# A change to a kernel

A Trainium2 kernel in raw Bass. Each change is traced through the code before it is run; then its result is given, and at the end why.

## The inputs

From the reference program:

~~~python
D_MODEL = 1024
BATCH = 1
SEQ = 512
DEPTH = 2
N_META = 16
NORM_EPS = 1e-6
SSM_D_INNER = 2 * D_MODEL
SSM_HEAD_DIM = 64
SSM_HEADS = SSM_D_INNER // SSM_HEAD_DIM
SSM_GROUPS = 4
SSM_HEADS_PER_GROUP = SSM_HEADS // SSM_GROUPS
SSM_STATE = 128
SSM_CONV = 4
SSM_CHUNK = 256
SSM_CONV_DIM = SSM_D_INNER + 2 * SSM_GROUPS * SSM_STATE
SSM_IN_DIM = SSM_D_INNER + SSM_CONV_DIM + SSM_HEADS
SB_HEAD_DIM = 64
SB_HEADS = D_MODEL // SB_HEAD_DIM
SB_WIDTH = SB_HEADS * SB_HEAD_DIM
SB_Q_BLOCK = 128
D_FF = 256 * ((8 * D_MODEL // 3 + 255) // 256)
FFN_CONV = 3
HEAD_DIM = 64
FOX_HEADS = 8
RET_HEADS = 8
FOX_WIDTH = FOX_HEADS * HEAD_DIM
RET_WIDTH = RET_HEADS * HEAD_DIM
EVEN_MIX_WIDTH = FOX_WIDTH + RET_WIDTH
FOX_Q_BLOCK = 128
RET_CHUNK = 128
EVEN_SIZES = (FOX_WIDTH, FOX_WIDTH, FOX_WIDTH, FOX_HEADS, RET_WIDTH, RET_WIDTH, RET_WIDTH, EVEN_MIX_WIDTH)
EVEN_IN = sum(EVEN_SIZES)
EVEN_SPLITS = tuple(int(v) for v in np.cumsum(EVEN_SIZES)[:-1])
NSA_HEADS = 16
def setup_inputs(seed=0):
    out = dict(first_inputs(seed))
    for name, value in second_inputs(seed + 1).items():
        if name != "x":
            out[name + "_2"] = value
    return out
def setup_inputs(seed=0):
    import zlib
    import numpy as np
    out = dict(_drawn_inputs(seed))
    spreads = {}
    factors = {'kv_norm': 4.857,
     'sb_norm': 8.0,
     'ffn_norm': 2.926,
     'ffn_conv_b': 2.876,
     'even_b_f_2': 42.352,
     'even_gn_g_2': 2.894,
     'odd_norm_g_2': 3.478,
     'odd_b_gate_2': 7.019,
     'odd_pe_k_2': 8.0,
     'odd_pe_v_2': 3.523}
    for name, (base, spread) in spreads.items():
        noise = np.random.default_rng([zlib.crc32(name.encode()), seed]).standard_normal(out[name].shape)
        drawn = base * np.exp(spread * noise) if base else spread * noise
        out[name] = jnp.asarray(drawn.astype(out[name].dtype))
    for name, factor in factors.items():
        out[name] = (out[name] * factor).astype(out[name].dtype)
    return out
~~~

## The kernel

This version passes the check below. Parts that the changes do not touch are left out, as marked.

~~~python
from contextlib import ExitStack
import numpy as np
import concourse.bass as bass
from concourse import mybir
F32 = mybir.dt.float32
ACT = mybir.ActivationFunctionType
ALU = mybir.AluOpType
AX = mybir.AxisListType
P = 128
D = 1024
KD = D // P
META = 16
S = 512
L = META + S
LH = L // 2
SKIP = META - 2
L1 = L - SKIP
BANK = 512
# ... lines 19 to 21 left out
GROUPS = 4
# ... lines 23 to 32 left out
RETH = 8
# ... lines 34 to 63 left out
def ssd_order():
    def projections(g):
        return [("B", g, 0), ("C", g, 0)] + [("x", g, j) for j in range(4)]
    def through(g, tiles):
        out = [("carry", g, 0)]
        then = [("z", g + 1, 0), ("bt", g + 1, 0)] if g + 1 < GROUPS else []
# ... lines 70 to 119 left out
STREAM = [("ssd", len(SSD_UNITS)), ("ffn0a", 11), ("down0a", 8), ("ffn0b", 11), ("down0b", 8),
# ... lines 121 to 123 left out
          ("ev_z", 4), ("eout", 4),
          ("od_q", 4), ("od_kc", 1), ("od_vc", 1), ("od_ks", 1), ("od_kw", 1), ("od_vs", 1),
          ("od_vw", 1), ("od_z", 4), ("ck", 2), ("cv", 2), ("oout", 4)]
TILES = [("ssd", len(SSD_M)), ("ffn0a", 22), ("down0a", 8), ("ffn0b", 22), ("down0b", 8),
# ... lines 128 to 130 left out
         ("ev_z", 6), ("eout", 8),
# ... lines 132 to 139 left out
MIX = [(kind, t, part) for t in range(RETH // 2)
# ... lines 141 to 169 left out
def build(nc, x_in, stream, down, params_in, tables_in, out):
    ctx = ExitStack()
    with ctx:
        def sb(name, shape):
            return ctx.enter_context(nc.sbuf_tensor(name, shape, F32))
# ... lines 175 to 182 left out
        def sem(name):
            if name not in sems:
                sems[name] = ctx.enter_context(nc.semaphore(name))
            return sems[name]
# ... lines 187 to 189 left out
        uT, uT_at = sb_at("uT", [P, KD, L])
        sq = sb("sq", [P, 2, L])
# ... lines 192 to 202 left out
        PD = ctx.enter_context(nc.psum_tensor("PD", [P, 2, BANK], F32))
        def prm(name, rows=P):
            at, n = PARAMS[name]
            return par[0:rows, at:at + n]
# ... lines 207 to 223 left out
        round_over("uT", uT_at, 0, KD * L)
# ... lines 225 to 229 left out
        def r32(ap, first=None):
            for at, cols, t in rounded[ap.tensor.name]:
                if at == first or first is None and at <= ap.offset < at + cols:
                    return bass.AP(tensor=t, offset=ap.offset - at if at else ap.offset,
                                   ap=((cols, P),) + tuple(ap.ap)[1:])
        def split(ap, first=None):
            return r32(ap, first).bitcast(F32)
# ... lines 237 to 240 left out
        yh, yl = (arena[:, n * KD * S:(n + 1) * KD * S].rearrange("p (k l) -> p k l", k=KD) for n in range(2))
# ... lines 242 to 265 left out
        PD_flat = PD[:, :, :].rearrange("p a b -> p (a b)")
# ... lines 267 to 333 left out
        def y_high(g):
# ... lines 335 to 347 left out
        def decays(e):
            return ssd["Dm"][:, e % 4, :] if e % 4 < 2 else sq[:, e % 4 - 2, 0:512]
# ... lines 350 to 353 left out
        def sb_z(u, e):
            return [PC[:, e, 0:432], PS[e][:, 0:416], PS[e][:, BANK:2 * BANK]][u % 3]
        def sb_out(j):
            return PD[:, :, :].rearrange("p a b -> p (a b)")[:, 2 * BANK - L:2 * BANK]
        vT = arena[:, sbm["W"].offset:sbm["W"].offset + KD * L].rearrange("p (k l) -> p k l", k=KD)
# ... lines 359 to 367 stand in the diff
            kind, _, part = MIX[n]
            ret = kind == "ret"
            tiles = ([(0, 0)], [(1, 0), (3, 384)], [(2, 0)]) if ret else ([(3, 0)], [(2, 0), (0, 384)], [(1, 0)])
            return [(a, at, S - P * a if ret else P * (a + 1)) for a, at in tiles[part]]
        def mix_x_of(n):
# ... lines 373 to 387 left out
        uT_flat = uT[:, :, :].rearrange("p k l -> p (k l)")
        od_table = uT_flat[:, 0:4 * S].rearrange("p (n e c) -> p n e c", n=2, e=2)
        def od_table_of(t, e):
            return od_table[:, t % 2, e, :] if t else sq[:, e, 0:S]
# ... lines 392 to 402 left out
        uv = uT[:, :, 0:S]
# ... lines 404 to 416 left out
        def _(sp):
            def load_stage(stage, n, first_unit=0):
# ... lines 419 to 422 left out
                def load(it, r, first):
                    if in_run:
                        h = H0[stage] + r
                        slot, ready = raw_slot(h), raw_ready[h % HS]
                        if run_start and first and r < HS:
                            sp.wait_ge(ps_full, M0[stage])
                        elif not first or h >= HS:
                            done, value = rest_done(h - 2)
                            sp.wait_ge(done, value if first else it * R + value)
                    else:
# ... lines 433 to 435 left out
                        if not first:
                            sp.wait_ge(ps_full, it * per + used_up(U0[stage] + r) - per)
                        elif stage == "ck":
                            done, value = rest_done(H0["od_z"] + 2 + r)
                            sp.wait_ge(done, value)
                        elif stage == "cv":
                            sp.wait_ge(ps_full, M0["ck"] + r)
                        elif before in RUN_OF:
                            sp.wait_ge(ps_full, M0[stage])
                        elif n_ >= R:
                            sp.wait_ge(ps_full, used_up(U0[stage] + r - R))
                    sp.dma_start(slot[:, 0:width],
                                 src[bass.ds(it * R + src0 + r, 1), :, :].rearrange("a p n -> (a p) n")
                                 ).then_inc(ready, 16)
                if stage == "ssd":
                    load(0, 1, True)
                    sp.dma_start(par[:, PAR_A:], params_in[:, PAR_A:]).then_inc(sem("loaded_b"), 16)
# ... lines 453 to 456 left out
                if full > 1:
                    with sp.Fori(1, full) as it:
# ... lines 459 to 464 left out
            def stage_start(stage):
                at = names.index(stage)
                return names[at - 1] if at else stage
            sp.dma_start(par[:, 0:PAR_A], params_in[:, 0:PAR_A]).then_inc(loaded, 16)
            sp.dma_start(raw_slot(0), stream[0:1, :, :].rearrange("a p n -> (a p) n")).then_inc(raw_ready[0], 16)
# ... lines 470 to 489 stand in the diff
                            sp.wait_ge(h_upd, H_BASE["even"] + KD)
                        sp.dma_start(ev["decay"].rearrange("p a b -> p (a b)"), tables_in[:, at:at + 2 * S]
                                     ).then_inc(sem("decay_in"), 16)
                if stage == "eout":
                    load_stage("eout", 4, 2)
                if stage == "od_vw":
                    load_stage("od_z", 1)
                    sp.wait_ge(sem("pad2"), 1)
                    for which, (raw, moved) in enumerate((("kc", 1), ("vc", 1), ("ks", 0), ("kw", 0))):
                        sp.wait_ge(sem("odk_full"), 2 * which + 2)
                        for gg in range(NG):
                            src = odr[raw][DH * (gg % 2):DH * (gg % 2) + DH, gg // 2, :]
                            if moved:
                                dst = od["A2"][:, which, gg, :, :].rearrange("p j c -> p (j c)")
                                w = CB + 2
                                sp.dma_start(dst[0:DH, :], src).then_inc(sem("dup"), 16)
                                sp.dma_start(dst[DH:P, 0:15 * w], src[:, w:16 * w]).then_inc(sem("dup"), 16)
                                sp.dma_start(dst[DH:P, 15 * w:15 * w + CB], src[:, 1:1 + CB]).then_inc(sem("dup"), 16)
                            else:
                                dst = od["ksd" if raw == "ks" else "kwd"][:, gg, :]
                                sp.dma_start(dst[0:DH, :], src).then_inc(sem("dup"), 16)
                                sp.dma_start(dst[DH:P, :], src).then_inc(sem("dup"), 16)
                if stage == "od_z":
                    sp.wait_ge(sem("dup"), 16 * 10 * NG)
                    at, n = TABLES["cmp_bias"]
                    sp.dma_start(od["cmp_bias"].rearrange("p a b -> p (a b)"), tables_in[:, at:at + n]
                                 ).then_inc(sem("loaded_b"), 16)
            for k in range(0, KD, 2):
                sp.wait_ge(sem("out_full"), k + 2)
                sp.dma_start(out.rearrange("p (k l) -> p k l", k=KD)[:, k:k + 2, :], uv[:, k:k + 2, :]).then_inc(stored, 16)
            sp.wait_ge(stored, 16 * KD // 2)
        @block.tensor
        def _(pe):
# ... lines 523 to 527 left out
            def stats(name, width, tokens=False):
# ... lines 529 to 532 left out
                busy({"ffn0": 3, "ffn1": 4, "even": 4, "odd": 4}.get(name, 0), PD[:, 0, :])
                pe.wait_ge(sem("total_full"), NORM[name] + 1)
                if name == "even":
                    mm(PC[:, 1, 0:S], ones, sq[:, 1, 0:S], start=True, stop=True)
                for a, b in pieces(width):
                    last = mm(pc[:, v0 + a:v0 + b], ones, sd[:, a:b], start=True, stop=True)
                if tokens:
                    for t, at in enumerate(range(0, width, P)):
                        n = min(P, width - at)
                        last = mm(PD[0:n, 0, t:t + 1], sd[:, at:at + n], ones[:, 0:1], start=True, stop=True)
                last.then_inc(sem("sum_done"), 1)
            def three(out_, a, ah, b, bh, start, stop):
                mm(out_, r32(ah), r32(bh), start=start, stop=False)
                mm(out_, r32(ah), r32(b), start=False, stop=False)
                return mm(out_, r32(a), r32(bh), start=False, stop=stop)
# ... lines 548 to 586 left out
            def sel(g, e):
                h = HPG * g + e
                return pick[0:96, h:h + 1].to_broadcast([96, P])
# ... lines 590 to 594 left out
            def pe_step(what, g, j):
# ... lines 596 to 612 left out
                elif what in ("B", "C", "x", "z"):
# ... lines 614 to 618 left out
                    project("ssd", 0, 1, M, unit, KD, mcol, uT, uh, first).then_inc(ps_full, 1)
                elif what == "s":
# ... lines 621 to 623 left out
                    project("ssd", 0, 1, M, unit, 4, P * (j % 4), x_of(g), y_high(g),
# ... lines 625 to 706 left out
            def ffn_pe(i):
                n = ffn_width(i)
                for half, part in enumerate("ab"):
                    if half == 0:
                        project_units(f"ffn{i}{part}", range(FIRST), uT[:, :, 0:n], uh[:, :, 0:n],
# ... lines 712 to 848 left out
            def late_gate(stage, m):
                if m == 0:
                    unit_ready(stage, 0, 3)
                project(stage, 0, 2 * R, 6 + m, 3, KD, m * P, uv, uhs, tile=PD[:, m, :]).then_inc(sem("late_z"), 1)
# ... lines 853 to 885 left out
            def fox_outputs(n):
# ... lines 887 to 890 left out
                if part == 0 and t:
                    pe.wait_ge(sem("y_raw"), 2 * t - 1)
# ... lines 893 to 912 left out
            def group_mean(t):
                pe.wait_ge(sem("go_full"), t + 1)
                mm(PD[:, 1, :], ev["mean"], ev["go"], start=True, stop=True).then_inc(sem("gm_full"), 1)
            late_gate("ev_z", 0)
            pe.wait_ge(sem("ev_full"), 9)
# ... lines 918 to 923 left out
            pe.wait_ge(sem("zs_full"), 8)
# ... lines 925 to 936 left out
            project_units("eout", 4, yl, yh, (sem("y_full"), [2 * k if k < 4 else 2 * k - 7 for k in range(KD)]))
# ... lines 938 to 963 left out
            def compressed():
# ... lines 965 to 970 left out
                pe.wait_ge(sem("zs_full"), 15)
# ... lines 972 to 1018 left out
            def odd_outputs(n):
# ... lines 1020 to 1022 left out
                if n == 0:
                    pe.wait_ge(sem("od_full"), 5)
                    pe.wait_ge(sem("zs_full"), 16)
# ... lines 1026 to 1058 left out
            project_units("oout", 4, yl, yh, (sem("y_full"), 8))
            stats("last", S)
        @block.scalar
        def _(act):
            A = nc.scalar.activation
            act.wait_ge(loaded, 16)
            def hand_over(name, h, k, high=None):
                width = h.shape[2]
                act.wait_ge(h_upd, H_BASE[name] + k + 1)
                if high is not None:
                    A(r32(high[:, k, 0:width]), h[:, k, :], ACT.Copy, scale=gain_of(name, k)).then_inc(sem("uh_full"), 1)
# ... lines 1070 to 1075 left out
                else:
                    if k >= 2:
                        act.wait_ge(sem("sq_seen"), SQ_BASE[name] + k - 1)
                    A(sq[:, k % 2, 0:width], h[:, k, :], ACT.Square).then_inc(sq_full, 1)
            def deviation(name, width, tokens=False):
# ... lines 1081 to 1094 left out
                if tokens:
                    full = width // P
                    A(rstd_t[:, 0:full], PD[:, 0, 0:full], ACT.Sqrt, bias=bias, scale=1.0 / D)
                    if width % P:
                        n = width % P
                        A(rstd_t[0:n, full:full + 1], PD[0:n, 0, full:full + 1], ACT.Sqrt, bias=bias[0:n], scale=1.0 / D)
                if name == "even":
                    A(sq[:, 1, 0:S], PC[:, 1, 0:S], ACT.Sqrt, bias=prm("eps"), scale=1.0 / D)
                signal(act, sd_full)
            def high_part(stage, it, r):
# ... lines 1105 to 1111 left out
                if real in WEIGHT_GAIN:
                    for k in range(KD):
                        cols = slice(256 * k, 256 * k + 256)
                        last = A(r32(high_slot(h)[:, cols]), raw_slot(h)[:, cols], ACT.Copy,
                                 scale=prm(WEIGHT_GAIN[real])[:, k:k + 1])
                    last.then_inc(sem("high_full"), 1)
                else:
                    A(r32(high_slot(h)[:, 0:width]), raw_slot(h)[:, 0:width], ACT.Copy).then_inc(sem("high_full"), 1)
# ... lines 1120 to 1124 left out
            def high_piece(h, n):
# ... lines 1126 to 1128 left out
                last = A(r32(high_slot(h)[:, cut]), raw_slot(h)[:, cut], ACT.Copy)
                if n == PIECES - 1:
                    last.then_inc(sem("high_full"), 1)
            def watch(stage, n_tiles, per_unit, each=None):
                for r in range(n_tiles // per_unit):
                    tile_wait(act, stage, 0, n_tiles, (r + 1) * per_unit - 1)
                    high_next(stage, 0, r)
                    if each:
                        for j in range(r * per_unit, (r + 1) * per_unit):
                            each(j)
            high_part("ssd", 0, 0)
            for k in range(KD):
                if k % 2 == 0:
                    act.wait_ge(sem(f"x_in{k // 2}"), 16)
                A(r32(uh[:, k, :]), hT[:, k, :], ACT.Copy, scale=prm("ssd_norm")[:, k:k + 1]).then_inc(sem("uh0_full"), 1)
                if k >= 2:
                    act.wait_ge(sem("sum_seen"), k - 1)
                A(sq[:, k % 2, :], hT[:, k, :], ACT.Square).then_inc(sem("square_full"), 1)
            high_part("ssd", 0, 1)
            def act_step(what, g, j):
# ... lines 1149 to 1185 left out
                elif what == "bt":
                    act.wait_ge(ps_full, M + 1)
                    A(ssd["Btok"][0:META, 0, :], t[0:META, BANK:BANK + P], ACT.Copy)
                    A(ssd["Btok"][:, 1:5, :].rearrange("p a b -> p (a b)"), t[:, 0:BANK], ACT.Copy)
# ... lines 1190 to 1204 left out
                elif what == "pair":
# ... lines 1206 to 1208 left out
                    A(r32(y_high(g)[:, j, :], 0), x, ACT.Copy, scale=prm("gate_norm")[:, 4 * g + j:4 * g + j + 1]
# ... lines 1210 to 1220 left out
            def ffn_act(i):
# ... lines 1222 to 1224 left out
                for half, part in enumerate("ab"):
                    stage = f"ffn{i}{part}"
                    n0 = DK * (2 * i + half)
                    for r in range(DK):
                        for m, raw in ((0, "rawg"), (1, "rawv")):
                            if raw_tile(i, half, r, m) >= 0:
                                tile_wait(act, stage, 0, 2 * R, 2 * r + m)
                                A(ffn[raw][:, FCONV - 1:FCONV - 1 + n],
                                  tile_of(stage, 2 * r + m)[:, first_column(n):first_column(n) + n], ACT.Copy)
# ... lines 1234 to 1238 left out
                        if half == 0 and r < 2:
                            for k in range(4 * r, 4 * r + 4):
                                act.wait_ge(sem("n_raw"), 8 * i + k + 1)
                                A(r32(uh2[:, k, 0:n], NORMED), sq[:, k % 2, 0:n], ACT.Copy).then_inc(sem("nh_full"), 1)
# ... lines 1243 to 1252 left out
            for t, at in enumerate(range(0, L, P)):
                n = min(P, L - at)
                tile_wait(act, "vt", 0, 2, t)
                A(sbm["v"][0:n, t, :], tile_of("vt", t)[0:n, :], ACT.Copy).then_inc(free_of("vt", t), 1)
# ... lines 1257 to 1272 left out
            def sb_high(j):
                act.wait_ge(sem("o_full"), j + 1)
                A(r32(oh[:, j, :], 0), sb_out(j), ACT.Copy).then_inc(sem("oT_high"), 1)
# ... lines 1276 to 1301 left out
            def silu_z(stage, z, base, n=8):
                for j in range(n):
                    act.wait_ge(sem("zs_full"), base + j + 1)
# ... lines 1305 to 1307 left out
            def late_silu(z, base, j):
                act.wait_ge(sem("zs_full"), base + j + 1)
                A(z[:, j, :], z[:, j, :], ACT.Silu)
            silu_z("ev_z", ev["z"], 0, 6)
# ... lines 1312 to 1323 left out
                        signal(act, sem("fx_e"))
            def fox_copy(n):
                f = mix_before(n)[0]
                used = sum(w for _, _, w in mix_parts(n))
                act.wait_ge(sem("fx_t"), 2 * f + 2)
# ... lines 1329 to 1335 stand in the diff
            nc.scalar.preload_act_table_set("natural_log_exp_and_others")
            mix_ahead(2)
            for n in range(len(MIX) + 4):
                t = n // 6
                if n < len(MIX) and MIX[n][0] == "fox":
# ... lines 1341 to 1343 left out
                if n % 6 == 4 and n < len(MIX):
                    act.wait_ge(sem("gd_full"), t + 1)
                    A(ev["go"], ev["gd"], ACT.Square).then_inc(sem("go_full"), 1)
                if n % 6 == 5:
                    act.wait_ge(sem("gm_full"), t + 1)
                    A(ev["go"], PD[:, 1, :], ACT.Ln, bias=prm("gn_eps")).then_inc(sem("gl_full"), 1)
                    act.wait_ge(sem("gl_full"), t + 1)
                    A(ev["go"], ev["go"], ACT.Exp, scale=-0.5).then_inc(sem("gr_full"), 1)
# ... lines 1352 to 1368 left out
            for which, stage in enumerate(("ck", "cv")):
                for hid in range(2):
                    tile_wait(act, stage, 0, 2, hid)
                    t = tile_of(stage, hid)
                    A(od["hb"][:, 2 * which + hid:2 * which + hid + 1], t[:, CB:CW], ACT.Copy)
# ... lines 1374 to 1378 left out
                    else:
                        A(od["h1v"][:, hid, 0, :, :], t[:, 0:CB].unsqueeze(1).to_broadcast([P, 4, CB]), ACT.Silu, bias=b_)
                        for g in range(1, NG):
                            A(od["h1v"][:, hid, g, :, :], t[:, CW * g:CW * g + CB].unsqueeze(1).to_broadcast([P, 4, CB]),
# ... lines 1383 to 1386 left out
            A(od["kcmp"], PC[:, 0, 0:P], ACT.Copy)
# ... lines 1388 to 1401 left out
            def odd_copy(n):
# ... lines 1403 to 1406 left out
                A(od["PT"][:, f % 2, 1, :], PC[:, 1, :], ACT.Copy).then_inc(sem("ns_c1"), 1)
# ... lines 1408 to 1413 left out
            for i in range(4):
                rows = slice(CB * i, CB * (i + 1))
                A(od["Vbd"][rows, :, i * DH:(i + 1) * DH], PD[rows, 0, 0:256].rearrange("p (g d) -> p g d", g=NG), ACT.Copy)
# ... lines 1417 to 1419 left out
            for n in range(len(ODD) + 3):
# ... lines 1421 to 1424 left out
                if n >= 3 and ODD[n - 3][0] == "pair" and ODD[n - 3][2] == 4:
                    t = ODD[n - 3][1]
                    act.wait_ge(sem("ny_raw"), t + 1)
                    A(r32(yh[:, t, :], 0), sq[:, t % 2, 0:S], ACT.Copy).then_inc(sem("ny_high"), 1)
# ... lines 1429 to 1433 left out
        def _(dve):
# ... lines 1435 to 1438 left out
            def take_over(name, h, k, low=None, high=None):
                width = h.shape[2]
                if low is not None:
                    dve.wait_ge(sem("uh_full"), HI_BASE[name] + k + 1)
                    V.scalar_tensor_tensor(r32(low[:, k, 0:width]), h[:, k, :], gain_of(name, k),
                                           split(high[:, k, 0:width]), ALU.mult, ALU.subtract).then_inc(u_full, 1)
                acc, squared = sd[:, 0:width], sq[:, k % 2, 0:width]
                if name == "ffn0":
                    return
                if name == "even":
                    for n, (acc, eps) in enumerate(((sd[:, 0:S], 0.0), (sq[:, 1, 0:S], 0.0))):
                        dve.wait_ge(sq_full, SQ_BASE[name] + 2 * k + n + 1)
                        if k == 0:
                            V.tensor_copy(acc, sq[:, 0, 0:S])
                        else:
                            V.tensor_tensor(acc, acc, sq[:, 0, 0:S], ALU.add)
                        signal(dve, sem("sq_seen"))
                else:
                    dve.wait_ge(sq_full, SQ_BASE[name] + k + 1)
                    if k == 1:
                        V.tensor_tensor(acc, sq[:, 0, 0:width], squared, ALU.add)
# ... lines 1460 to 1464 left out
                if k == KD - 1:
                    if name == "even":
                        V.scalar_tensor_tensor(sd[:, 0:S], sq[:, 1, 0:S], EPS, sd[:, 0:S], ALU.mult, ALU.add)
# ... lines 1468 to 1483 left out
            def scaled(stage, n, dst, width, scale=None, done=None, each=None, then=None, at=0):
                v0 = first_column(width)
                for j in range(n):
                    tile_wait(dve, stage, 0, 2, j)
                    t = tile_of(stage, j)[:, v0:v0 + width]
                    if scale is None:
                        V.tensor_tensor(dst[:, j, 0:width], t, rstd[:, 0:width], ALU.mult).then_inc(free_of(stage, j), 1)
                    else:
                        V.scalar_tensor_tensor(dst[:, j, 0:width], t, scale, rstd[:, at:at + width], ALU.mult, ALU.mult
                                               ).then_inc(free_of(stage, j), 1)
                    if each:
                        signal(dve, each)
                    if then:
                        then(j)
                if done:
                    signal(dve, done)
# ... lines 1500 to 1502 left out
            V.tensor_tensor(w_dt, w_dt, prm("ssd_norm").unsqueeze(2).to_broadcast([P, KD, 32]), ALU.mult
                            ).then_inc(sem("wdt_full"), 1)
            for k in range(KD):
# ... lines 1506 to 1508 left out
                V.scalar_tensor_tensor(r32(uT[:, k, :]), hT[:, k, :], prm("ssd_norm")[:, k:k + 1], split(uh[:, k, :]),
                                       ALU.mult, ALU.subtract).then_inc(sem("u0_full"), 1)
                dve.wait_ge(sem("square_full"), k + 1)
                if k == 1:
                    V.tensor_tensor(sd[:, :], sq[:, 0, :], sq[:, 1, :], ALU.add)
                    dve.drain()
                    dve.sem_inc(sem("sum_seen"), 2)
                elif k > 1:
                    V.tensor_tensor(sd[:, :], sd[:, :], sq[:, k % 2, :], ALU.add)
# ... lines 1518 to 1522 left out
            def of_heads(a, n, c, g):
                return a[0:n, c, g * HPG:(g + 1) * HPG].unsqueeze(2).to_broadcast([n, HPG, DH])
            def three_parts():
# ... lines 1526 to 1534 left out
                V.tensor_tensor(left[rows[0], :], acs_keep, acs_parts[rows[0], :].bitcast(F32), ALU.subtract)
# ... lines 1536 to 1542 left out
                V.tensor_tensor(acs_parts[rows[2], :], left[rows[2], :], acs_parts[rows[2], :].bitcast(F32), ALU.subtract)
                signal(dve, sem("parts_full"))
            def dve_step(what, g, j):
# ... lines 1546 to 1604 left out
                elif what == "end":
                    dve.wait_ge(ps_full, M + 1)
                    V.tensor_tensor(ssd["w2"][0:META, 0, :], t[0:META, 0:32], ssd["acsT"][0:META, 0, :], ALU.subtract)
                    V.tensor_tensor(ssd["w2"][:, 1:5, :], t[:, 32:160].rearrange("p (a b) -> p a b", a=4),
                                    ssd["acsT"][:, 1:5, :], ALU.subtract).then_inc(sem("wdiff_full"), 1)
# ... lines 1610 to 1615 left out
                elif what == "gram":
# ... lines 1617 to 1620 left out
                    V.tensor_tensor(ssd["Gm"][:, :, :], t[:, 0:BANK].rearrange("p (a b) -> p a b", a=4),
                                    prm("mask_sl").unsqueeze(1).to_broadcast([P, 4, P]), ALU.mult).then_inc(free, 1)
                elif what == "l0":
                    dve.wait_ge(ps_full, M + 1)
                    V.tensor_tensor(L0[0:META, :, :], t[0:META, 0:HPG * META].rearrange("p (h l) -> p h l", h=HPG),
                                    ssd["acsT"][0:META, 0, g * HPG:(g + 1) * HPG].unsqueeze(2).to_broadcast(
                                        [META, HPG, META]), ALU.subtract).then_inc(free, 1)
# ... lines 1628 to 1649 left out
                elif what == "carry" and j == 0:
                    dve.wait_ge(sem("l0_exp"), g + 1)
                    V.tensor_tensor(L0[0:META, :, :], L0[0:META, :, :],
                                    ssd["Gm0"][0:META, :].unsqueeze(1).to_broadcast([META, HPG, META]), ALU.mult
                                    ).then_inc(sem("m0_full"), 1)
                elif what == "decay":
                    dve.wait_ge(sem("pc_full"), HPG * g + j + 1)
                    V.tensor_tensor(decays(j).rearrange("p (c l) -> p c l", c=4), spread_of(j).rearrange("p (c l) -> p c l", c=4),
                                    ssd["acsT"][:, 1:5, g * HPG + j:g * HPG + j + 1].to_broadcast([P, 4, P]), ALU.max
# ... lines 1659 to 1671 left out
                elif what == "low":
                    x = x_of(g)[:, j, :]
                    dve.wait_ge(sem("yh_full"), 4 * g + j + 1)
                    V.scalar_tensor_tensor(r32(x, 0), x, prm("gate_norm")[:, 4 * g + j:4 * g + j + 1], split(y_high(g)[:, j, :], 0),
                                           ALU.mult, ALU.subtract).then_inc(sem("yn_full"), 1)
# ... lines 1677 to 1688 left out
            for step in SSD:
                dve_step(*step)
                if step[0] == "s" and step[1] == GROUPS - 1 and step[2]:
                    take_over("ffn0", hT, step[2] - 1, uT, uh)
            take_over("ffn0", hT, KD - 1, uT, uh)
            gained = [(stage, r) for stage in WEIGHT_GAIN for r in range(4)]
            def gained_rest(n):
# ... lines 1696 to 1698 left out
                for k in range(KD):
                    cut = slice(256 * k, 256 * k + 256)
                    last = V.scalar_tensor_tensor(r32(rest[:, cut]), raw[:, cut], prm(WEIGHT_GAIN[stage])[:, k:k + 1],
                                                  split(top[:, cut]), ALU.mult, ALU.subtract)
# ... lines 1703 to 1718 left out
            def ffn_dve(i):
# ... lines 1720 to 1723 left out
                if i:
# ... lines 1725 to 1727 left out
                    for name, of, m in (("w_f", "even_norm", FOXH), ("w_gate", "odd_norm", 48)):
                        w = prm(name).rearrange("p (k m) -> p k m", k=KD)
                        V.tensor_tensor(w, w, prm(of).unsqueeze(2).to_broadcast([P, KD, m]), ALU.mult
                                        ).then_inc(sem("wf_full"), 1)
                inverse(f"ffn{i}", width)
                def normalised(k):
                    for n in (k, k + 1):
                        V.scalar_tensor_tensor(sq[:, n % 2, 0:width], h[:, n, :], gain_of(f"ffn{i}", n), rstd[:, 0:width],
                                               ALU.mult, ALU.mult).then_inc(sem("n_raw"), 1)
                    for n in (k, k + 1):
                        dve.wait_ge(sem("nh_full"), 8 * i + n + 1)
                        V.tensor_tensor(r32(ul2[:, n, 0:width], NORMED), sq[:, n % 2, 0:width],
                                        split(uh2[:, n, 0:width], NORMED), ALU.subtract
# ... lines 1741 to 1750 left out
                for half, part in enumerate("ab"):
                    stage = f"ffn{i}{part}"
                    n0 = DK * (2 * i + half)
                    for r in range(DK):
# ... lines 1755 to 1777 left out
                        V.tensor_copy(r32(hi, 0), glu)
                        dve.drain()
                        V.tensor_tensor(r32(rest, 0), glu, split(hi, 0), ALU.subtract).then_inc(sem("act_full"), 1)
# ... lines 1781 to 1787 left out
                    elif i == 0:
                        residual(f"down{i}{part}", "sb", hT, uT, uh)
# ... lines 1790 to 1795 left out
            scaled("sbv", 8, vT, L, done=sem("vT_full"), then=lambda j: gained_rest(2 + j // 2) if j % 2 else None)
            scaled("sbk", 8, sbm["kT"], L, done=sem("qkv_full"), then=lambda j: gained_rest(6 + j // 2) if j % 2 else None)
            V.memset(sbm["qT"][:, :, 0:SKIP], 0.0)
            scaled("sbq", 8, sbm["qT"][:, :, SKIP:], L1, DH ** -0.5, sem("qkv_full"),
                   then=lambda j: gained_rest(10 + j // 2) if j in (1, 3) else None, at=SKIP)
# ... lines 1801 to 1803 left out
                    V.tensor_scalar(sbm["A"][:, e, sb_zone(u)], sb_z(u, e), TOP, None, ALU.min).then_inc(sem("z_top"), 1)
# ... lines 1805 to 1807 left out
                    V.tensor_tensor(sbm["SP"][:, e, sb_zone(u)], sb_z(u, e), sbm["A"][:, e, sb_zone(u)], ALU.max
                                    ).then_inc(sem("sp_full2"), 1)
            def sb_low(j):
                dve.wait_ge(sem("oT_high"), j + 1)
                V.tensor_tensor(r32(ol[:, j, :], 0), sb_out(j), split(oh[:, j, :], 0), ALU.subtract
# ... lines 1813 to 1823 left out
            residual("wo", "ffn1", h1, uT, uh)
            ffn_dve(1)
            inverse("even", S, True)
            scaled("ev_qf", 4, ev["q"][:, 0:4, :], S, DH ** -0.5, sem("ev_full"))
            scaled("ev_kf", 4, ev["k"][:, 0:4, :], S, done=sem("ev_full"))
# ... lines 1829 to 1843 left out
            V.tensor_tensor(fl, fl, fv, ALU.subtract)
            dve.drain()
            V.tensor_tensor_scan(ev["negc"][0:FOXH, :], fone, fl, 0.0, ALU.mult, ALU.add)
            signal(dve, sem("negc_full"))
            evacuate_v("ev_vf", 2, ev["vf"], done=sem("ev_full"))
            scaled("ev_qr", 4, ev["q"][:, 4:8, :], S, done=sem("ev_full"))
            scaled("ev_kr", 4, ev["k"][:, 4:8, :], S, done=sem("ev_full"))
            evacuate_v("ev_vr", 2, ev["vr"])
            dve.drain()
            V.reciprocal(sq[:, 1, 0:S], sq[:, 1, 0:S])
            def centred(t):
                v3 = ev["vr"][:, t, :].rearrange("p (h d) -> p h d", h=RETH)
                total = sq[:, 0, RETH * t:RETH * (t + 1)]
                V.tensor_reduce(total, v3, AX.X, ALU.add)
                dve.drain()
                V.scalar_tensor_tensor(v3, total.unsqueeze(2).to_broadcast([P, RETH, DH]), -1.0 / DH, v3,
                                       ALU.mult, ALU.add).then_inc(sem("ev_full"), 1)
            def residual_stream(k):
                if k < 4:
                    centred(k)
                V.scalar_tensor_tensor(h2[:, k, :], h2[:, k, :], prm("final_norm")[:, k:k + 1], sq[:, 1, 0:S],
                                       ALU.mult, ALU.mult)
            scaled("ev_z", 6, ev["z"], S, each=sem("zs_full"), then=residual_stream)
            def late_z(z, of, m):
                dve.wait_ge(sem("late_z"), of + m + 1)
                V.tensor_tensor(z[:, 6 + m, :], PD[:, m, :], rstd[:, 0:S], ALU.mult)
                signal(dve, sem("zs_full"))
            def mix_x(n):
                kind, t, part = MIX[n]
                f, r = mix_before(n)
                dve.wait_ge(sem("mix_s"), f + r + 1)
                if kind == "ret":
                    if part == 0:
                        dve.wait_ge(sem("decay_in"), 16 * (t + 1))
                    for i, at, w in mix_parts(n):
                        last = V.tensor_tensor(mix_x_of(n)[:, :, at:at + w],
                                               PS[n % 2].rearrange("p (e c) -> p e c", e=2)[:, :, at:at + w],
                                               ev["decay"][:, :, 0:w], ALU.mult)
# ... lines 1882 to 1888 stand in the diff
                        V.tensor_tensor_reduce(out=mix_x_of(n)[:, e, at:at + w], in0=mix_s(n, e)[:, at:at + w],
                                               in1=mix_sums_of(2 * t + e)[:, 0:w], scale=-1.0, scalar=3e38, op0=ALU.add,
                                               op1=ALU.min, accum_out=ev["nm"][:, f % 4, c:c + 1])
                signal(dve, sem("fx_x"))
            def mix_invert(n):
# ... lines 1894 to 1898 left out
                V.reciprocal(r, r).then_inc(sem("fx_r"), 1)
            def fox_copy(n):
                f = mix_before(n)[0]
                used = sum(w for _, _, w in mix_parts(n))
                dve.wait_ge(sem("fx_t"), 2 * f + 1)
# ... lines 1904 to 1910 stand in the diff
            for n in range(2):
                mix_x(n)
            mix_invert(0)
            late_z(ev["z"], 0, 1)
            mix_x(2)
            residual_stream(7)
            dve.drain()
            for n in range(len(MIX) + 4):
                t = n // 6
                if n < len(MIX) and MIX[n][0] == "fox":
                    fox_copy(n)
                if n % 6 == 4 and n < len(MIX):
                    dve.wait_ge(sem("ro_full"), t + 1)
                    V.tensor_copy(ev["gd"], PD[:, 1, :]).then_inc(sem("gd_full"), 1)
# ... lines 1925 to 1938 stand in the diff
                    mix_low(2 * t - 2, t - 1)
                if n >= 6 and n % 6 == 3:
                    mix_low(2 * t - 1, 3 + t)
            residual("eout", "odd", h2, uv, uhs)
            inverse("odd", S, True)
# ... lines 1944 to 1946 left out
            scaled("od_q", 8, od["q"], S, DH ** -0.5, sem("od_full"))
# ... lines 1948 to 1952 left out
            for x in ("kc", "vc", "ks", "kw"):
# ... lines 1954 to 1960 left out
                else:
                    scaled(f"od_{x}", 2, odr[x], S)
# ... lines 1963 to 1966 left out
            def positions():
                dve.wait_ge(sem("dup"), 16 * 10 * NG)
                for which, pe_ in enumerate(("pe_k", "pe_v")):
                    for o in range(2):
                        last = V.tensor_copy(od["A2"][:, which, :, 0:16:2, CB + o],
                                             prm(pe_)[:, 8 * o:8 * o + 8].unsqueeze(1).to_broadcast([P, NG, 8]))
                last.then_inc(sem("pe_in"), 1)
            scaled("od_z", 6, od["z"], S, each=sem("zs_full"),
                   then=lambda j: positions() if j == 4 else None)
            def odd_x(n):
# ... lines 1977 to 1984 left out
                if kind == "blocks":
# ... lines 1986 to 1995 left out
                    V.tensor_tensor(X3, X3, od["mxc"].unsqueeze(2).to_broadcast([P, 16, CB]), ALU.subtract
# ... lines 1997 to 2033 left out
            for n in range(len(ODD) + 4):
# ... lines 2035 to 2046 left out
                if n >= 2 and n - 2 < len(ODD) and ODD[n - 2][0] == "pair" and ODD[n - 2][2] == 4:
                    t = ODD[n - 2][1]
                    dve.wait_ge(sem("no_full"), t + 1)
                    V.tensor_tensor(sq[:, t % 2, 0:S], PD[:, t % 2, :], od["z"][:, t, :], ALU.mult).then_inc(sem("ny_raw"), 1)
                if n >= 4 and n - 4 < len(ODD) and ODD[n - 4][0] == "pair" and ODD[n - 4][2] == 4:
                    t = ODD[n - 4][1]
                    dve.wait_ge(sem("ny_high"), t + 1)
                    V.tensor_tensor(r32(yl[:, t, :], 0), sq[:, t % 2, 0:S], split(yh[:, t, :], 0), ALU.subtract
# ... lines 2055 to 2061 left out
        def _(pool):
            G = nc.gpsimd
            pool.wait_ge(loaded, 16)
            def rest(h, width):
                low, raw, high = (slot(h) for slot in (rest_slot, raw_slot, high_slot))
                for a in range(0, width, width // PIECES):
                    cut = slice(a, a + width // PIECES)
                    last = G.tensor_tensor(r32(low[:, cut]), raw[:, cut], split(high[:, cut]), ALU.subtract)
                last.then_inc(sem("rest_full"), 1)
            def piece(h, n):
# ... lines 2072 to 2075 left out
                last = G.tensor_tensor(r32(low[:, cut]), raw[:, cut], split(high[:, cut]), ALU.subtract)
# ... lines 2077 to 2099 left out
            def square_sum(k):
                pool.wait_ge(sq_full, SQ_BASE["ffn0"] + k + 1)
                if k == 1:
                    G.tensor_tensor(sd[:, :], sq[:, 0, :], sq[:, 1, :], ALU.add)
                    pool.drain()
                    pool.sem_inc(sem("sq_seen"), 2)
                elif k > 1:
                    G.tensor_tensor(sd[:, :], sd[:, :], sq[:, k % 2, :], ALU.add)
# ... lines 2108 to 2165 left out
            G.tensor_tensor(od["cg"], od["gates"].rearrange("p (h b) a -> p h b a", b=3)[:, :, 0, :],
                            prm("cmp_seen").rearrange("p (a c) -> p a c", a=4)[:, :, 0].unsqueeze(1).to_broadcast([P, NH, 4]),
# ... lines 2168 to 2175 left out
            for n, (kind, t, u) in enumerate(ODD):
                f, c = odd_before(n)
                if kind == "blocks":
# ... lines 2179 to 2182 left out
                    G.tensor_tensor(od_x[:, n % 4, 1, :].rearrange("p (a i c) -> p i a c", a=4, i=4),
                                    od_x[:, n % 4, 0, :].rearrange("p (i a c) -> p i a c", i=4, a=4),
                                    od["cfc"].rearrange("p (i a) -> p i a", i=4).unsqueeze(3).to_broadcast([P, 4, 4, CB]),
# ... lines 2186 to 2228 left out
    ev = i["even_w_in_2"][0]
# ... lines 2230 to 2318 left out
~~~

## The check

Each version is built for the chip and then run in the instruction-level simulator with its race detector on. The run must end, and the outputs must be finite and agree with the reference within bounds. A version can fail by a data race, a semaphore race, a deadlock, NaN or inf, wrong values, a read of memory that it has not written, or a refusal by the build. The simulator fills memory that was never written with NaN and refuses most reads of bytes that still belong to an earlier tile.

## Change 1, to the kernel above

~~~diff
--- before.py
+++ after.py
@@ -359,9 +359,11 @@
         ev = carve([("q", 8, S), ("k", 8, S), ("vf", 4, S), ("vr", 4, S), ("z", 8, S), ("negc", S),
                     ("decay", 2, S), ("go", S), ("gd", S), ("mean", P), ("nm", 4, 4), ("rs", 4, 4), ("X", 4, 2, S),
                     ("PT", 2, 2, S)])
-        mix_sums = uT[:, :, :].rearrange("p k l -> p (k l)")[:, 0:8 * S].rearrange("p (h c) -> p h c", h=8)
+        mix_sums = uT[:, :, :].rearrange("p k l -> p (k l)")[:, 0:4 * S].rearrange("p (h c) -> p h c", h=4)
         def mix_sums_of(h):
-            return (ev["go"], ev["gd"])[h] if h < 2 else mix_sums[:, h, :]
+            if h < 2:
+                return (ev["go"], ev["gd"])[h]
+            return sq[:, h - 2, 0:S] if h < 4 else mix_sums[:, h - 4, :]
         def mix_before(n):
             return tuple(sum(kind == of for kind, _, _ in MIX[:n]) for of in ("fox", "ret"))
         def mix_parts(n):
@@ -470,20 +472,24 @@
             for k in range(0, KD, 2):
                 sp.dma_start(hT[:, k:k + 2, :].rearrange("p k l -> p (k l)"), x_in[:, k * L:(k + 2) * L]
                              ).then_inc(sem(f"x_in{k // 2}"), 16)
+            def spread_sums(h):
+                row = ev["negc"][h:h + 1, :]
+                sp.dma_start(mix_sums_of(h), row.unsqueeze(1).to_broadcast([1, P, S])
+                             ).then_inc(sem(f"negc_in{h // 2 % 2}"), 16)
             for stage, n in STREAM:
                 load_stage(stage, 2 if stage == "eout" else n, 1 if stage in ("ssd", "od_z") else 0)
                 if stage in ("ev_z", "eout"):
                     for t in range(0, 1) if stage == "ev_z" else range(1, 4):
                         at = TABLES["decay"][0] + 2 * S * t
-                        if t:
+                        if t == 0:
+                            sp.wait_ge(sem("negc_full"), 1)
+                            for h in range(4):
+                                spread_sums(h)
+                        elif t < 3:
                             sp.wait_ge(sem("late_z"), 2)
                             sp.wait_ge(sem("fx_x"), 3 * t - 2)
-                        else:
-                            sp.wait_ge(sem("negc_full"), 1)
-                        for h in (2 * t, 2 * t + 1):
-                            row = ev["negc"][h:h + 1, :]
-                            sp.dma_start(mix_sums_of(h), row.unsqueeze(1).to_broadcast([1, P, S])
-                                         ).then_inc(sem("negc_in"), 16)
+                            for h in (2 * t + 2, 2 * t + 3):
+                                spread_sums(h)
                         if t:
                             sp.wait_ge(sem("rt_x"), 3 * t)
                         else:
@@ -1329,7 +1335,7 @@
                 A(ev["PT"][:, f % 2, 1, 0:used], PC[:, 1, 0:used], ACT.Copy).then_inc(sem("fx_c1"), 1)
             def mix_high(c, k):
                 act.wait_ge(sem("y_raw"), c + 1)
-                A(r32(yh[:, k, :], 0), sq[:, c % 2, 0:S], ACT.Copy).then_inc(sem("y_high"), 1)
+                A(r32(yh[:, k, :], 0), ev["z"][:, k, :], ACT.Copy).then_inc(sem("y_high"), 1)
             mix_ahead(0)
             late_silu(ev["z"], 0, 7)
             signal(act, sem("z_full2"))
@@ -1882,7 +1888,7 @@
                     last.then_inc(sem("rt_x"), 1)
                     return
                 if part == 0:
-                    dve.wait_ge(sem("negc_in"), 32 * (t + 1))
+                    dve.wait_ge(sem(f"negc_in{t % 2}"), 32 * (t // 2 + 1))
                 for e in range(2):
                     for m, (a, at, w) in enumerate(mix_parts(n)):
                         c = 2 * e + m
@@ -1904,7 +1910,7 @@
                 V.tensor_copy(ev["PT"][:, f % 2, 0, 0:used], PC[:, 0, 0:used]).then_inc(sem("fx_c0"), 1)
             def mix_low(c, k):
                 dve.wait_ge(sem("y_high"), c + 1)
-                V.tensor_tensor(r32(yl[:, k, :], 0), sq[:, c % 2, 0:S], split(yh[:, k, :], 0), ALU.subtract
+                V.tensor_tensor(r32(yl[:, k, :], 0), ev["z"][:, k, :], split(yh[:, k, :], 0), ALU.subtract
                                 ).then_inc(sem("y_full"), 1)
             late_z(ev["z"], 0, 0)
             residual_stream(6)
@@ -1925,14 +1931,15 @@
                 if n >= 6 and n % 6 == 1:
                     dve.wait_ge(sem("z_full2"), 1)
                     dve.wait_ge(sem("fo_full"), t)
-                    V.tensor_tensor(sq[:, 0, 0:S], PD[:, 0, :], ev["z"][:, t - 1, :], ALU.mult).then_inc(sem("y_raw"), 1)
+                    V.tensor_tensor(ev["z"][:, t - 1, :], PD[:, 0, :], ev["z"][:, t - 1, :], ALU.mult
+                                    ).then_inc(sem("y_raw"), 1)
                 if n + 3 < len(MIX):
                     mix_x(n + 3)
                 mix_invert(n + 2)
                 if n >= 6 and n % 6 == 1:
                     dve.wait_ge(sem("gr_full"), t)
-                    y = sq[:, 1, 0:S]
-                    V.scalar_tensor_tensor(y, ev["gd"], prm("gn_g")[:, t - 1:t], ev["z"][:, 3 + t, :], ALU.mult, ALU.mult)
+                    y = ev["z"][:, 3 + t, :]
+                    V.scalar_tensor_tensor(y, ev["gd"], prm("gn_g")[:, t - 1:t], y, ALU.mult, ALU.mult)
                     dve.drain()
                     V.tensor_tensor(y, y, ev["go"], ALU.mult).then_inc(sem("y_raw"), 1)
                 if n >= 6 and n % 6 == 2:
~~~

### Trace

**Step 1. Hunks in order.**
- Hunk 1: `mix_sums` shrinks from 8 to 4 rows of `uT`. `mix_sums_of(h)` now gives `go`, `gd` for h = 0, 1, `sq[:, 0, 0:S]`, `sq[:, 1, 0:S]` for h = 2, 3, and `uT` rows 0 to 3 for h = 4 to 7.
- Hunk 2: SP gets `spread_sums(h)`. Rows 0 to 3 go out at t = 0, rows 4, 5 at t = 1, rows 6, 7 at t = 2. The semaphore splits into `negc_in0` and `negc_in1`.
- Hunk 3: ACT `mix_high` reads `ev["z"][:, k, :]` in place of `sq`.
- Hunk 4: the DVE wait becomes `negc_in{t % 2}` at `32 * (t // 2 + 1)`.
- Hunk 5: DVE `mix_low` reads `ev["z"][:, k, :]`.
- Hunk 6: the gated outputs are written in place in `ev["z"]`, rows t-1 and 3+t, with operands from `PD[:, 0, :]`, `gd` and `go`.

**Step 2. Row mapping.** With S = 512, `mix_sums` covers flat columns 0 to 2047 of `uT`. Rows h = 4..7 map to 0..3, so h = 7 ends at 2048, inside KD * L = 8 * 528 = 4224. `sq` is [P, 2, L], so `sq[:, h - 2, 0:S]` takes rows 0 and 1 within bounds. The fox read `mix_sums_of(2 * t + e)` uses the same function, so writer and reader agree for every t from 0 to 3. No index fault appears.

**Step 3. Semaphore counts.** t = 0: h = 0, 1 give `negc_in0` = 32, and the wait is 32 * 1. t = 1: h = 2, 3 have h // 2 % 2 = 1, so `negc_in1` = 32, wait 32. t = 2: h = 4, 5 bring `negc_in0` to 64, wait 64. t = 3: h = 6, 7 bring `negc_in1` to 64, wait 64.

Can increments of a later pair help an earlier wait? h = 4, 5 are issued after `fx_x` >= 3*1-2 = 1, and `signal(dve, sem("fx_x"))` for the first fox part comes after its wait on `negc_in0` >= 32. h = 6, 7 are issued after `fx_x` >= 4, which is the first part of t = 1, past its wait on `negc_in1`. The Trainium skill (DMA: Bandwidth & Descriptors) warns about two in-flight DMAs sharing one semaphore, but each pair is awaited at its full sum. The split keeps pairs in flight apart, and these counts hold.

**Step 4. Who uses `sq[:, 0:2, 0:S]` when h = 2, 3 land?** SP now runs, at stage `ev_z`, t == 0:
`sp.wait_ge(sem("negc_full"), 1)` and then `for h in range(4): spread_sums(h)`.
The only new-buffer guard is `negc_full`. DVE signals it right after `V.tensor_tensor_scan(ev["negc"]...)`. In DVE order after that signal stand:
- `evacuate_v("ev_vf")`, `scaled("ev_qr")`, `scaled("ev_kr")`, `evacuate_v("ev_vr")`;
- `V.reciprocal(sq[:, 1, 0:S], sq[:, 1, 0:S])`, a read and write of row 1;
- `centred(t)`, which writes and reads `total = sq[:, 0, 8t:8(t+1)]`, for k = 0..3;
- `residual_stream(k)`, which reads `sq[:, 1, 0:S]` as in1, for k = 0..5 inside `scaled("ev_z", 6, ...)`, then k = 6, then k = 7.

Could the preceding `load_stage("ev_z", 4)` delay SP past these? Its waits, through `rest_done`, release a slot for loading a unit. They must be met before ev_z's units are projected, so they cannot depend on the last `residual_stream` calls: `residual_stream(5)` itself follows tile 5 of `ev_z`, and calls 6 and 7 come later still. The exact ring depth is left out, but calls 6 and 7 can be settled without it.

**Step 5. Is `residual_stream(7)` ordered before the DMA of h = 3?** DVE order is: `late_z(ev["z"], 0, 0)`, `residual_stream(6)`, `mix_x(0)`, `mix_x(1)`, `mix_invert(0)`, `late_z(ev["z"], 0, 1)`, `mix_x(2)`, `residual_stream(7)`, `dve.drain()`.

MIX for t = 0 mixes ret and fox parts. If the first of them is fox, `mix_x(0)` waits for `negc_in0` >= 32, from DMAs that SP issues just before h = 2, 3 with no wait in between. If it is ret, `mix_x(0)` waits for `decay_in` >= 16, and the decay DMA is issued by SP after all four spreads. Either way DVE reaches `residual_stream(7)` only after SP has issued h = 0, 1, and SP goes directly on to h = 2 and 3. Hence SP cannot be waiting for `residual_stream(7)`; such a wait would close a cycle.

In the other direction, does DVE wait for `negc_in1` before call 7? Its first such wait is for the fox part 0 of t = 1. With three parts of each kind per t (`t = n // 6`), that is n >= 6, well after `residual_stream(7)`.

So the DMA write into `sq[:, 1, 0:S]` does not wait for the DVE read in `residual_stream(7)`. The suspicion follows through to a fault. If the DMA lands first, h2 row 7 is multiplied by a cumulative gate sum rather than the reciprocal. That would also hit call 6 and probably earlier ones, and `total` in row 0 for `centred`.

**Step 6. Why the earlier layout had no such overlap.** The removed lines sent only h = 0, 1 at t = 0, into `go` and `gd`. Rows 2 to 7 waited for `late_z` >= 2, which guards `uT` against the gate projections `project(stage, ..., uv, uhs, tile=PD[:, m, :])`. The new rows 2, 3 skip that wait. Even `late_z` >= 2 comes from PE and would not cover DVE call 7.

**Step 7. `uT` rows 0 to 3 for h = 4..7.** SP waits `late_z` >= 2 at t = 1 and t = 2, so the PE reads of `uv` are complete. The next printed writer of `uv` is `residual("eout", "odd", h2, uv, uhs)`, after the mix loop, whose fox reads stand earlier on DVE with the drain of `signal(dve, sem("fx_x"))` behind them. No fault here.

**Step 8. `ev["z"]` in place.** Row t-1 is written as `PD[:, 0, :] * z` with `y_raw` incremented, and row 3+t gets `gd * gn_g * z`, then `dve.drain()`, then `* go` and a second `y_raw`. For t = 1 the rows are 0 and 4; for t = 4 they are 3 and 7. Each row is written for one t only. ACT reads row k after `y_raw` >= c+1, with `mix_low(2 * t - 2, t - 1)` and `mix_low(2 * t - 1, 3 + t)` naming the same rows on DVE. ACT's `late_silu` on z is closed by `z_full2`. The element-aligned in-place operations have one PSUM input or all SBUF, and are legal. Moving the values out of `sq` makes `sq` free during the loop, as the new spreads need, but only from the loop's start.

**Step 9. Weighing.** The counts, row mapping and in-place z hold. The fault is the t = 0 broadcast of h = 3 (and h = 2) into `sq`, gated only by `negc_full`, against `residual_stream(7)` and (6), which still read the reciprocal in `sq[:, 1, 0:S]`. Against call 6, which DVE makes before `mix_x(0)`, it lacks order on every schedule, so the race detector should report it before any comparison. Wrong values would rank second. No deadlock is expected. The forecast is a data race on `sq`.

Verdict before the run: it fails with a data race (chance of passing: 4 in 100).

### Result

The version failed with a data race.

~~~text
RaceCondition: Single-core race (core 0)
WRITE(sq) without proper synchronization with prior op READ(sq) which is DVE instruction #1282, but this WRITE is only synchronized with DVE instructions through #1276. The current op is SDMA packets on HWDGE queue of SP (qSPDynamicHW) engines 0,1,2,3,4,5,6,7,8,9,10,11,12,13,14,15 (#144 on engine 0).
Prior Instruction I-22236 : DVE TensorScalarPtr out=[dt.float32@arena_set+10240:[[30864, 128], [1, 512]]] in=[dt.float32@sq_set:[[1056, 128], [1, 8], [0, 64]], -0.015625, dt.float32@arena_set+10240:[[30864, 128], [1, 512]]] op0=AluOpType.mult reverse0=False op1=AluOpType.add reverse1=False apply_transpose=False is_tensor_scalar_addr=False is_scalar_tensor_tensor=True is_tensor_tensor_scan=False negate_second_output=False  update:S[ev_full]++1
Current Instruction I-387 :  SP DMACopy out=[dt.float32@sq_set:[[1056, 128], [1, 1], [1, 512]]] in=[dt.float32@arena_set+78112:[[30864, 1], [0, 128], [1, 512]]] queue=qSPDynamicHW mode=Copy oob_is_err=True cce_op=AluOpType.bypass single_packet=False ant_dge_precooked=False  update:S[negc_in1]+=16
~~~

## Trying a fix

Steps 4 and 5 found this. DVE #1282 is `centred` reading `sq` row 0; the write, I-387, is h = 2 on `negc_in1`, ordered only through #1276. The repair needs a signal after `residual_stream(7)`, awaited at t == 1, since `mix_x` needs the t = 0 decay first.

~~~diff
--- before.py
+++ after.py
@@ -484,7 +484,11 @@
                         if t == 0:
                             sp.wait_ge(sem("negc_full"), 1)
-                            for h in range(4):
+                            for h in range(2):
                                 spread_sums(h)
                         elif t < 3:
+                            if t == 1:
+                                sp.wait_ge(sem("sums_free"), 1)
+                                for h in (2, 3):
+                                    spread_sums(h)
                             sp.wait_ge(sem("late_z"), 2)
                             sp.wait_ge(sem("fx_x"), 3 * t - 2)
@@ -1922,4 +1926,5 @@
             residual_stream(7)
             dve.drain()
+            dve.sem_inc(sem("sums_free"), 1)
             for n in range(len(MIX) + 4):
                 t = n // 6
~~~

The drain and increment follow every printed DVE use of `sq` before the loop, so both rows are free when h = 2 and 3 are issued. Rows 0, 1 and the first decay table precede the wait, so DVE can reach it. Each `negc_in` semaphore still gets two pairs in turn, 32 then 64. Remaining risks are one more semaphore, a left-out user of `sq`, and a left-out writer over `ev["z"]` that the first race hid. Chance of passing: 85 in 100.

The patched version passed the check.

The pass bears out the cause and clears the doubts about `ev["z"]` and one more semaphore; nothing ran on a chip. The patch cures the fault. It gives up the t = 0 issue of h = 2 and 3, which return behind the first `eout` loads; h = 4 to 7 stay ahead as the change wanted. One signal holds back row 0 too, which `centred` frees before `residual_stream(7)` frees row 1. The try says that the wait must stand at t == 1, but that is stricter than its reason, which asks only that the wait and the two spreads follow the t = 0 decay DMA. Whether they could stand right behind it, ahead of those loads, was not run, and left-out lines decide whether that would hang.

## Why change 1 failed

The deciding rule, from the Trainium skill's architecture page, is that engines are ordered only through semaphores and unsynced access to the same memory is a real hazard. Before the change no broadcast touched `sq`: rows 2 and 3 went to `uT`, so the temporaries of `centred` and the reciprocal needed no guard against SP. A chip could get wrong values too.

The trace in hindsight. The forecast was right. Steps 4 and 5 decided it: the t = 0 spreads enter `sq` while DVE still uses it. The trace put its weight on row 1 and calls 6 and 7; the reported pair is row 0 and `centred`, which those steps named only in passing.

Step 9 is false in "gated only by `negc_full`". The message orders SP through #1276, six before the read, while the 4 + 4 instructions of `ev_qr` and `ev_kr` alone lie between that signal and `centred`. Some other wait, likely in `load_stage`, orders more.

Step 4 left the ring depth open; the result shows that it does not cover `centred`. Step 5's cycle argument covers call 7 alone, since DVE makes call 6 before `mix_x(0)`. Call 6 rests on Step 4's argument: `late_z(ev["z"], 0, 0)` stands before it and waits for a projection from the last `ev_z` unit, so no wait in that `load_stage` can depend on call 6. The row 1 race was not run separately; the patched version closes both rows with one wait.

To carry over. When a DMA destination moves into a scratch buffer, list every remaining read and write of each row by the engines and by other DMAs, small temporaries included. For each that belongs before the DMA, find the semaphore or other order that puts it there; for each that belongs after it, the one that puts the DMA's completion before it.
